# A change to a kernel

A Trainium2 kernel in raw Bass. Each change is traced through the code before it is run; then its result is given, and at the end why.

## The inputs

From the reference program:

~~~python
D_MODEL = 1024
BATCH = 1
SEQ = 256
DEPTH = 2
N_HEADS = 16
HEAD_DIM = D_MODEL // N_HEADS
N_MIXERS = 2
DILATED_GROUPS = ((128, 1), (512, 4), (2048, 16))
N_DIL_GROUPS = len(DILATED_GROUPS)
N_KV_HEADS = 4
Q_PER_KV = N_HEADS // N_KV_HEADS
Q_BLOCK = 128
GRID_W = 64
ROPE_THETA = 10000.0
D_FF = (7 * D_MODEL) // 2
N_EXPERTS = 8
TOP_K = 2
N_MOD = 6
EPS = 1e-6
NEG_INF = -1e30
kernel_name = 'hybrid_dilated_axial_moe_encoder'
_drawn_inputs = setup_inputs
def setup_inputs(seed: int = 0) -> dict:
    key = jax.random.key(seed)
    ks = jax.random.split(key, 18)
    f32 = jnp.float32
    D = D_MODEL
    def nrm(k, shape, fan_in):
        return jax.random.normal(k, shape, f32) * (fan_in ** -0.5)
    return {
        'x': jax.random.normal(ks[0], (BATCH, SEQ, D), f32),
        'c': jax.random.normal(ks[1], (BATCH, D), f32),
        'mod_w': nrm(ks[2], (DEPTH, D, N_MOD * D), D),
        'mod_b': 0.02 * jax.random.normal(ks[3], (DEPTH, N_MOD * D), f32),
        'norm_g': 1.0 + 0.02 * jax.random.normal(ks[4], (DEPTH, 4, D), f32),
        'l0_w_in': nrm(ks[5], (D, N_DIL_GROUPS * 3 * D), D),
        'l0_w_out': nrm(ks[6], (D, D), D),
        'l0_ffn_w_gate': nrm(ks[7], (D, D_FF), D),
        'l0_ffn_w_up': nrm(ks[8], (D, D_FF), D),
        'l0_ffn_w_down': nrm(ks[9], (D_FF, D), D_FF),
        'l1_w_in': nrm(ks[10], (D, D + 2 * N_KV_HEADS * HEAD_DIM), D),
        'l1_q_norm_g': 1.0 + 0.02 * jax.random.normal(ks[11], (HEAD_DIM,), f32),
        'l1_k_norm_g': 1.0 + 0.02 * jax.random.normal(ks[12], (HEAD_DIM,), f32),
        'l1_w_out': nrm(ks[13], (D, D), D),
        'l1_router_w': nrm(ks[14], (D, N_EXPERTS), D),
        'l1_exp_w_gate': nrm(ks[15], (N_EXPERTS, D, D_FF), D),
        'l1_exp_w_up': nrm(ks[16], (N_EXPERTS, D, D_FF), D),
        'l1_exp_w_down': nrm(ks[17], (N_EXPERTS, D_FF, D), D_FF),
    }
def setup_inputs(seed=0):
    import zlib
    import numpy as np
    out = dict(_drawn_inputs(seed))
    spreads = {}
    factors = {'l1_q_norm_g': 3.654, 'l1_k_norm_g': 3.653}
    for name, (base, spread) in spreads.items():
        noise = np.random.default_rng([zlib.crc32(name.encode()), seed]).standard_normal(out[name].shape)
        drawn = base * np.exp(spread * noise) if base else spread * noise
        out[name] = __import__('jax').numpy.asarray(drawn.astype(out[name].dtype))
    for name, factor in factors.items():
        out[name] = (out[name] * factor).astype(out[name].dtype)
    return out
~~~

## The kernel

This version passes the check below. Parts that the changes do not touch are left out, as marked.

~~~python
from contextlib import ExitStack
import numpy as np
import concourse.bass as bass
from concourse import mybir
F32 = mybir.dt.float32
F32R = mybir.dt.float32r
BF16 = mybir.dt.bfloat16
I32 = mybir.dt.int32
ALU = mybir.AluOpType
ACT = mybir.ActivationFunctionType
AX = mybir.AxisListType.X
DGE_RING = 3072
# ... lines 13 to 22 left out
P = 128
D = 1024
T = 256
NT = T // P
# ... lines 27 to 35 left out
NEXTRA = 6
# ... lines 37 to 40 left out
BANK = 512
# ... lines 42 to 51 left out
M_FFN = M_WO0 + 4
NHALF = FF // 256
M_IN1 = M_FFN + 3 * NHALF
# ... lines 55 to 63 left out
FIRST_M = 6
SPILL = ((0, 64), (0, 192), (1, 192), (2, 64), (3, 64), (4, 64), (5, 64), (6, 128), (7, 128))
NS = len(SPILL)
LOOPS = NE + NEXTRA
# ... lines 68 to 74 left out
def sequence():
    steps = [(0, i) for i in range(NF)]
    wide = 0
    for q in range(WIDE + 1, FIRST_M):
# ... lines 79 to 83 left out
    return steps + [(FIRST_M, 0)]
# ... lines 85 to 93 left out
def as_landed():
    whole = set()
    for n, (q, i) in enumerate(SEQ):
# ... lines 97 to 100 left out
def tile_of(q, i):
    n = SEQ.index((q, i)) if q < FIRST_M else NF * q + i
# ... lines 103 to 105 left out
LOOPED = tile_of(FIRST_M, 1)
# ... lines 107 to 113 left out
C_ID, C_ONE, C_UP, C_IOTA, C_DESC, C_EI, C_ORDER, C_SPILL = 0, 128, 256, 384, 512, 520, 528, 536
# ... lines 115 to 119 left out
def constants():
# ... lines 121 to 123 left out
    c[:, C_UP:C_UP + P] = np.triu(np.ones((P, P)), 1)
# ... lines 125 to 132 left out
    for tt in range(NT):
        t = order[tt * P:(tt + 1) * P]
        for n, pos in enumerate((t // GRID_W, t % GRID_W)):
# ... lines 136 to 148 left out
def slope(h):
    return float(np.exp2(np.float32(-8.0 * (h + 1) / NH)))
def build(nc, dram, out):
    ctx = ExitStack()
    with ctx:
        def sb(name, shape, dt=F32):
            return ctx.enter_context(nc.sbuf_tensor(name, shape, dt))
        def sem(name):
            return ctx.enter_context(nc.semaphore(name))
        raw = [sb(f"raw{i}", [P, TILE]) for i in range(RAW)]
        whi = [sb(f"whi{i}", [P, TILE], F32R) for i in range(SPL)]
        wlo = [sb(f"wlo{i}", [P, TILE], F32R) for i in range(SPL)]
        mraw = [sb(f"mraw{i}", [P, D]) for i in range(MRAW)]
        acc = sb("acc", [P, D])
        xs = sb("xs", [P, NT, D])
        xo = sb("xo", [P, NT, D])
        oT = xo[:, :, :].rearrange("p a (b t) -> p (a b) t", t=T)
        ahi = sb("ahi", [P, KC, T], F32R)
        alo = sb("alo", [P, KC, T], F32R)
        gb = sb("gb", [P, D])
        cst = sb("cst", [P, NCONST])
        vcol = sb("vcol", [P, 72])
        bcol = sb("bcol", [P, 96])
        ccol = sb("ccol", [P, KC])
        mcol = sb("mcol", [P, 12, KC])
        acol = sb("acol", [P, 4, KC])
        gcol = sb("gcol", [P, 4, KC])
        ss = sb("ss", [P, 8, NT])
        rms = sb("rms", [P, 8, NT])
        rstd = sb("rstd", [P, 8, NT])
        gq = sb("gq", [P, 2, DH])
        zb = sb("zb", [P, P], BF16)
        arena = sb("arena", [P, 13312])
        rows = arena[:, 11776:12032].rearrange("p (a c) -> p a c", a=2)
        ht = arena[:, 0:KC * T].rearrange("p (k t) -> p k t", k=KC)
        dg = arena[:, 2048:3072]
        quarters = [arena[:, 3 * QKV * b:3 * QKV * (b + 1)] for b in range(2)]
# ... lines 186 to 188 left out
        SB = [b.rearrange("p (r k) -> p r k", r=2) for b in (arena[:, 9216:10240], arena[:, 10240:11264], gb[:, :])]
# ... lines 190 to 202 left out
        hhi = sb("hhi", [P, BANK], F32R)
        hlo = sb("hlo", [P, BANK], F32R)
        yacc = arena[:, 4096:6144].rearrange("p (t c) -> p t c", t=NT)
# ... lines 206 to 212 left out
        hhb = sb("hhb", [P, 4, P], F32R)
# ... lines 214 to 223 left out
        rw = sb("rw", [P, KC, NE])
        tab = sb("tab", [P, NEXTRA + 3, 4])
        cur = sb("cur", [P, 8])
        warm = sb("warm", [P, 1])
        eps = sb("eps", [P, 1])
        idf = sb("idf", [P, 16])
        ids = sb("ids", [1, 16], I32)
        nm = sb("nm", [P, 32])
        den = sb("den", [P, 32])
        rden = sb("rden", [P, 32])
        R = {name: 16 * n for n, name in enumerate((
# ... lines 235 to 248 left out
        ones = cst[:, C_ONE:C_ONE + P]
        upper = cst[:, C_UP:C_UP + P]
        iota = cst[:, C_IOTA:C_IOTA + P]
        ps = ctx.enter_context(nc.psum_tensor("ps", [P, 8 * BANK], F32))
        def bank(b, a=0, z=BANK):
            return ps[:, b * BANK + a:b * BANK + z]
        def half_bank(b, half=0):
            return ps[half * HP:half * HP + HP, b * BANK:(b + 1) * BANK]
# ... lines 257 to 271 left out
        w_used = sem("w_used")
# ... lines 273 to 278 left out
        colsum = sem("colsum")
        mcol_done = sem("mcol_done")
        turned = sem("turned")
        cols = sem("cols")
        c_act = sem("c_act")
        sq_done = sem("sq_done")
        rs_done = sem("rs_done")
        sqrt_done = sem("sqrt_done")
        hroot = sem("hroot")
        acol_done = sem("acol_done")
        xn_done = sem("xn_done")
        xT_done = sem("xT_done")
        ht_done = sem("ht_done")
        htv_done = sem("htv_done")
        first_out = sem("first_out")
        ahi_done = sem("ahi_done")
        alo_done = sem("alo_done")
# ... lines 296 to 298 left out
        gb_done = sem("gb_done")
        post_t = sem("post_t")
        x_new = sem("x_new")
# ... lines 302 to 335 left out
        y_add = sem("y_add")
# ... lines 337 to 359 left out
        first_acc = (acc, gb)
        first_banks = (7, 1)
        first_slots = [raw[SPL + i // 2][:, i % 2 * D:i % 2 * D + D] for i in range(2 * SPL)] + [m[:, :] for m in mraw]
# ... lines 363 to 380 left out
        def store(eng, c):
            eng.wait_ge(x_new, 7 + c // 2)
            for b in range(4):
                at = (c % 2 * 4 + b) * 16
                eng.dma_start(results[c, b], xs[at:at + 16, c // 2, :]).then_inc(stored, 16)
        @block.sync
        def _(sp):
            def raw_free(s, rr):
                if s in WHOLE:
                    sp.wait_ge(w_used, s + 1 + 6 * rr)
# ... lines 391 to 401 left out
            def qkv_tile(s):
                quarter, g, n = s // N_QKV, s % N_QKV // 3, s % 3
                fetch(M_QKV + s, 0, columns(w_in, g * 3 * D + n * D + quarter * 256), (KC, 256))
# ... lines 405 to 424 left out
            for k in range(4):
                fetch(M_WO0 + k, 0, rows_of(dram["l0_w_out"], 256 * k), (2, D))
# ... lines 427 to 429 left out
            def down(h, s, rr):
                fetch(s, rr, rows_of(dram["l0_ffn_w_down"], h * 256), (2, D))
# ... lines 432 to 439 left out
            for n, k in enumerate(IN1):
                fetch(M_IN1 + n, 0, columns(dram["l1_w_in"], 256 * k), (KC, 256))
            for k in range(4):
                fetch(M_WO1 + k, 0, rows_of(dram["l1_w_out"], 256 * k), (2, D))
# ... lines 444 to 462 left out
            def e_down_static(e, i, s):
                for k in range(2):
                    fetch(s + k, 0, dram["l1_exp_w_down"][bass.ds(e, 1), i * 512 + 256 * k:i * 512 + 256 * k + 256, :]
                          .rearrange("a (k p) c -> p (a k) c", p=P), (2, D))
# ... lines 467 to 482 left out
            for n, (q, i) in enumerate(SEQ):
                if (q, i) == (WIDE, 0):
                    sp.wait_ge(routed, 1)
                    for place in range(1, FIRST_M + 1):
# ... lines 487 to 496 left out
            e_gate(chosen[FIRST_M], 1, tile_of(FIRST_M, 1), 0)
            sp.wait_ge(routed, 2)
            loops = sp.value_load(ids[0:1, LOOPS:LOOPS + 1], min_val=1, max_val=NEXTRA + 1)
            with sp.Fori(0, loops) as p:
                e = sp.value_load(ids[0:1, bass.ds(p + FIRST_M, 1)], min_val=0, max_val=NE - 1)
                following = sp.value_load(ids[0:1, bass.ds(p + FIRST_M + 1, 1)], min_val=0, max_val=NE - 1)
                expert_tiles(FIRST_M, e, following, NF * p)
            e = sp.value_load(ids[0:1, bass.ds(loops + FIRST_M, 1)], min_val=0, max_val=NE - 1)
            expert_tiles(FIRST_M, e, None, NF * loops)
# ... lines 506 to 509 left out
        def _(pool):
            def fetch_vector(layer, v):
                for kc in range(KC):
                    waits(pool, mod_used, 48 * layer + 8 * v + kc - MRAW + 1 - 2 * KC)
                    src = dram["mod_w"][layer, kc * P:(kc + 1) * P, bass.ds(v * D, D)]
# ... lines 515 to 519 left out
            for c in range(4):
                for b in range(4):
                    at = (c % 2 * 4 + b) * 16
                    pool.dma_start(xs[at:at + 16, c // 2, :], tokens[c, b]).then_inc(x_ordered, 16)
# ... lines 524 to 528 left out
        def _(act):
            def high(s, rr=0):
                if s in WHOLE:
                    return
                n = split_at(s)
                act.wait_ge(landed[s % RAW], 16 * (s // RAW + 1) + 16 * rr)
# ... lines 535 to 546 stand in the diff
                                   bias=eps[:, 0:1]).then_inc(sqrt_done, 1)
            def modulated(k, split=True):
                act.wait_ge(acol_done, k + 1)
                for q in range(4):
                    if q < 2:
                        act.wait_ge(xT_done, 4 * k + q + 1)
                        for j in range(2):
                            kc = 2 * q + j
                            ins = act.activation(*in_order(k, kc, bank(turned_bank(k, q), j * T, j * T + T)), ACT.Identity,
                                                 bias=shift_of(k)[:, kc:kc + 1], scale=acol[:, k, kc:kc + 1])
# ... lines 557 to 564 left out
            def gate_row(k):
                act.wait_ge(gbp_done, k + 1)
                act.activation(gb[:, :], ps[:, 4 * BANK:6 * BANK], ACT.Copy).then_inc(gb_done, 1)
# ... lines 568 to 572 left out
            for tt in range(NT):
                act.dma_start(xs[:, tt, :], dram["x"][0, tt * P:tt * P + P, :]).then_inc(x_landed, 16)
            for n, name in enumerate(("l1_q_norm_g", "l1_k_norm_g")):
# ... lines 576 to 583 left out
            squares(0, [xs[:, tt, :] for tt in range(NT)])
# ... lines 585 to 592 left out
            def evacuate_qkv(s):
                quarter, g, n = s // N_QKV, s % N_QKV // 3, s % 3
                act.wait_ge(w_used, M_QKV + s + 1)
                src = bank(s % 2)
                if n == 0:
                    waits(act, s_done, 4 * (quarter - 1))
                    ins = act.activation(QT[quarter % 2][:, g, :, :], src, ACT.Copy, scale=float(DH) ** -0.5)
# ... lines 600 to 605 left out
            def exponentials(u):
                act.wait_ge(nm_done, u + 1)
                for r in range(2):
                    ins = act.activation(SB[u % 3][:, r, :], SB[u % 3][:, r, :], ACT.Exp,
                                         bias=nm[:, 2 * u + r:2 * u + r + 1],
                                         accum_out=den[:, 2 * u + r:2 * u + r + 1])
                ins.then_inc(e_done, 1)
            def copy_turned(u):
                act.wait_ge(pt_done, u + 1)
                act.activation(PT[:, u % 2, :, :].rearrange("p r k -> p (r k)"), ps[:, 4 * BANK:6 * BANK],
# ... lines 616 to 649 left out
            def mixer_out(at, m, sub, pairs, split):
                for q in range(split, 4):
                    turned_high(q, pairs - 6 + 2 * q)
                for j in range(3):
                    high(m + j + SPL)
                gate_row(sub)
# ... lines 656 to 662 stand in the diff
            before_channel(0)
            modulated(1)
            high(M_WO0 + 3 + SPL)
            def silu(f, used):
                act.wait_ge(w_used, used)
# ... lines 668 to 672 left out
            def dense_high(f, used):
                act.wait_ge(h_ready, f + 1)
                act.wait_ge(w_used, used)
# ... lines 676 to 688 left out
            dense_high(NHALF - 1, M_IN1 - 1)
            high(M_IN1 - 2 + SPL)
            gate_row(1)
            squares_out(3, 1, M_IN1)
            before_channel(1)
            modulated(2)
            high(M_IN1 - 1 + SPL)
            def copy_heads(n):
                act.wait_ge(pt_done, 16 + n + 1)
                q, src = TURNED[n], bank(4 + n % 2)
                if q < 4:
                    ins = act.activation(QT1[:, 2 * q:2 * q + 2, :], src, ACT.Copy, scale=float(DH) ** -0.5)
# ... lines 701 to 703 left out
            for n, k in enumerate(IN1):
# ... lines 705 to 707 left out
                if n == 5:
                    act.activation(warm[:, :], ones[:, 0:1], ACT.Exp)
                    copy_heads(2)
                act.wait_ge(w_used, M_IN1 + n + 1)
                if k < 5:
                    if n:
                        act.wait_ge(rope, 2 + (n - 1) * ROPE_TILE)
                    act.activation(t2[:, 0].rearrange("p t h d -> p (t h d)"), bank(n % 2), ACT.Square)
                act.activation(qkv[:, :, k * 256:k * 256 + 256], bank(n % 2).rearrange("p (t c) -> p t c", t=NT),
                               ACT.Copy).then_inc(in1_evac, 1)
                high(M_IN1 + n + SPL)
                if k < 5:
                    act.wait_ge(rope, 3 + n * ROPE_TILE)
                    act.activation(hs1[:, 0, k], hs1[:, 1, k], ACT.Sqrt).then_inc(hroot, 1)
# ... lines 722 to 726 left out
            for t in range(20):
                if t < 16:
                    u = t
                    act.wait_ge(nm_done, 16 + u + 1)
                    for r in range(2):
                        ins = act.activation(P1[:, u % 3, r * T:r * T + T], bank(2 * (u % 2) + r, 0, T), ACT.Exp,
                                             bias=nm[:, 2 * u + r:2 * u + r + 1],
                                             accum_out=den[:, 2 * u + r:2 * u + r + 1])
# ... lines 735 to 751 left out
            def evacuate_gather(dst, hi, n, b, unit, earlier):
                act.wait_ge(gath, unit)
                waits(act, glo_done, earlier)
                for kc in range(KC):
                    ins = act.activation(dst[:, kc, :], ps[:, b * BANK + kc * n:b * BANK + (kc + 1) * n], ACT.Identity,
                                         bias=shift_of(3)[:, kc:kc + 1], scale=acol[:, 3, kc:kc + 1])
# ... lines 758 to 761 left out
            def gathered_part(q, b, kcs):
# ... lines 763 to 766 left out
                for kc in kcs:
                    ins = act.activation(xg[:, kc, :], ps[:, b * BANK + kc * P:b * BANK + (kc + 1) * P], ACT.Identity,
                                         bias=shift_of(3)[:, kc:kc + 1], scale=acol[:, 3, kc:kc + 1])
# ... lines 770 to 778 left out
            def evacuate_gathers(q, b, p=0):
                same = q == FIRST_M + 1
                evacuate_gather(xg, None if same else ahi[:, :, 0:P], P, b, gathers(q) + p + 1, splits(q) + p)
            def step(q, i, before, rr=0, tiles=6, aside=None, early=None, left=None, gathered=None):
                s, kind = tile_of(q, i), PASSES[q]
                high(s + SPL, rr)
                if left is not None:
                    act.wait_ge(w_used, s)
# ... lines 787 to 798 left out
                if q == WIDE:
                    act.wait_ge(w_used, s + 2)
# ... lines 801 to 806 left out
                if q == WIDE:
                    act.wait_ge(w_used, s + 4)
                    act.activation(sb_u, bank(3), ACT.Copy).then_inc(ub_copied, 1)
                elif kind == "S":
                    act.wait_ge(w_used, s + 4)
# ... lines 812 to 822 left out
            def high_again(p, s, rr):
                act.wait_ge(w_used, s + 4 + 6 * rr)
                act.activation(ahi[:, :, 0:P], xg, ACT.Copy).then_inc(ghi_done, 1)
            def expert_pass(q, p=0, final=False):
# ... lines 827 to 833 left out
                if final:
                    hidden_high(NHALF + steps_a(q) + NF - 1 + rr)
                    gate_row(3)
                    act.wait_ge(w_used, tile_of(q + 1, 0) + 2 + 6 * rr)
                else:
                    step(q + 1, 0, (q, NF - 1), rr)
                    act.wait_ge(w_used, tile_of(q + 1, 1) + 6 * rr)
                act.activation(ye, ps[:, 0:2 * BANK], ACT.Copy).then_inc(ye_done, 1)
            gathered_whole(0, 4)
            act.activation(warm[:, :], ones[:, 0:1], ACT.Silu)
            for n, (q, i) in enumerate(SEQ):
# ... lines 845 to 851 left out
                elif i == 5 and q == FIRST_M - 1:
                    gathered = FIRST_M
                left = SEQ[n - 2] if n >= 2 and SEQ[n - 2][1] == NF - 1 and SEQ[n - 2][0] != WIDE else None
                step(q, i, SEQ[n - 1] if n else None, 0, 6 if n else 4, None, early, left, gathered)
            act.wait_ge(w_used, tile_of(FIRST_M, 1))
            act.activation(ye[0:HP, 0:BANK], half_bank(0, 0), ACT.Copy)
            act.activation(ye[HP:P, BANK:2 * BANK], half_bank(0, 1), ACT.Copy).then_inc(ye_done, 1)
            act.wait_ge(routed, 2)
            loops = act.value_load(ids[0:1, LOOPS:LOOPS + 1], min_val=1, max_val=NEXTRA + 1)
            with act.Fori(0, loops) as p:
# ... lines 862 to 868 stand in the diff
        def _(pe):
            def ready(s, rr=0):
                pe.wait_ge(lo_done, split_at(s) + 1 + 6 * rr)
            def products(dst, stat, mov, start, stop, last=False, weights_still=False):
                pe.matmul(dst, stat[0], mov[0], start=start, stop=False, skip_group_check=True)
# ... lines 874 to 884 left out
            def tokens_by_columns(b, s, rr=0, stage=None):
# ... lines 886 to 893 left out
                ins.then_inc(w_used, 1)
            def columns_by_tokens(b, s, rr=0, stage=None):
# ... lines 896 to 902 left out
                ins.then_inc(w_used, 1)
            def transpose_stream(k, src_ready):
                for tt in range(NT):
                    src_ready(tt)
                    for q in range(4):
                        for j in range(2):
                            kc = 2 * q + j
                            ins = pe.transpose(bank(turned_bank(k, q), (2 * j + tt) * P, (2 * j + tt + 1) * P),
                                               xo[:, tt, kc * P:(kc + 1) * P], ident)
                        if tt == NT - 1:
                            ins.then_inc(xT_done, 1)
            def column_sums(V, b=7):
                pe.wait_ge(mod_used, 8 * V + 8 - 2 * KC)
                waits(pe, mcol_done, V)
                for kc in range(KC):
                    ins = pe.matmul(bank(b, kc, kc + 1), acc[:, kc * P:(kc + 1) * P], ones[:, 0:1], start=True, stop=True)
# ... lines 919 to 930 left out
            def first_steps_sums(V):
                pe.wait_ge(first_used, len(BY_STEPS[0]) + (len(BY_STEPS[1]) if V else 0))
                for j in range(KC):
                    ins = pe.matmul(bank(first_banks[V], j, j + 1), first_acc[V][:, j * P:(j + 1) * P], ones[:, 0:1],
                                    start=not BY_SUMS[V], stop=True, skip_group_check=True)
                ins.then_inc(colsum, 1)
            def spread_gate(sub):
                pe.wait_ge(dg_done, sub + 1)
                for kc in range(KC):
                    ins = pe.matmul(ps[:, 4 * BANK + kc * P:4 * BANK + (kc + 1) * P], ones, dg[:, kc * P:(kc + 1) * P],
# ... lines 941 to 948 left out
            def through_boundary(sub):
                c = 2 * sub + 1
                idle_products(6, ((sq_done, 2 * c + 1), (sq_done, 2 * c + 2), (rs_done, 2 * c + 2),
                                  (post_t, 2 * sub + 1), (post_t, 2 * sub + 2), (x_new, 2 * sub + 1)), 3)
                idle_products(6, ((x_new, 2 * sub + 2), (sq_done, 2 * c + 3)), 1)
# ... lines 954 to 965 left out
            def out_part(k, m, sub, j, tt):
                if tt == 0:
                    pe.wait_ge(alo_done, 4 * k + j + 1)
                    ready(m + j)
                    if j == 3:
                        spread_gate(sub)
                for n in range(2):
                    for kk in range(2):
                        kc = 2 * j + kk
                        ins = products(bank(2 * tt + n), act_T(kc, tt * P, tt * P + P),
                                       weights(m + j, kk * D + n * BANK, kk * D + n * BANK + BANK),
                                       kc == 0, kc == KC - 1, tt == NT - 1 and n == 1 and kk == 1)
                if tt == NT - 1:
                    ins.then_inc(w_used, 1)
                elif j == 3:
                    ins.then_inc(first_out, 1)
            def mixer_out(k, m, sub, done):
# ... lines 983 to 1068 left out
            def down_tile(f, s, rr, last=False):
                pe.wait_ge(hlo_done, f + 1)
                ready(s, rr)
                for tt in range(NT):
# ... lines 1073 to 1078 left out
                    if last and tt == 0:
                        ins.then_inc(first_out, 1)
                ins.then_inc(w_used, 1)
# ... lines 1082 to 1212 left out
            def tile_products(s, rr, high, low, before_tail=None):
# ... lines 1214 to 1223 left out
                ins.then_inc(w_used, 1)
            def tail_ahead(s, high, low, tail_high, tail_low):
# ... lines 1226 to 1238 left out
                ins.then_inc(w_used, 1)
# ... lines 1240 to 1255 left out
            def gate_beside_up(q, b, s, k):
                landed_whole(s)
                landed_whole(s + 1)
                for kk in range(4):
                    kc = 4 * k + kk
                    for half in range(2):
# ... lines 1262 to 1264 left out
                        if kk == 3:
                            ins.then_inc(w_used, 1)
            def down_halves(i, s, k):
# ... lines 1268 to 1274 left out
                ins.then_inc(w_used, 1)
# ... lines 1276 to 1318 left out
            def scatter(q, tt, b, p=0, after_first=True):
# ... lines 1320 to 1324 left out
                if tt and after_first:
                    pe.wait_ge(y_add, 4 * (q - 2 + p) + 3)
# ... lines 1327 to 1339 left out
            def step(q, i, before, p=0, middle=None, n=0):
# ... lines 1341 to 1357 left out
                if q == WIDE:
# ... lines 1359 to 1361 left out
                    pe.wait_ge(y_add, 1 + 4 * ((i + 1) // 2))
# ... lines 1363 to 1383 left out
            def gather_next(q, p=0):
                if q:
                    pe.wait_ge(y_add, 4 * (q - 1 + p) + 1)
# ... lines 1387 to 1396 left out
            def middle_of(q, i, p=0, final=False):
# ... lines 1398 to 1409 left out
                if i == 5:
                    return lambda: (turn_gates(q, 6), gather_next(q) if q == FIRST_M - 1 else None)
# ... lines 1412 to 1425 left out
            for n, (q, i) in enumerate(SEQ):
                step(q, i, SEQ[n - 1] if n else None, 0, middle_of(q, i), n)
            pe.wait_ge(routed, 2)
            loops = pe.value_load(ids[0:1, LOOPS:LOOPS + 1], min_val=1, max_val=NEXTRA + 1)
            with pe.Fori(0, loops) as p:
                expert_pass(FIRST_M, p)
            expert_pass(FIRST_M, loops, True)
            pe.wait_ge(y_add, 4 * (FIRST_M - 1 + loops) + 1)
            scatter(FIRST_M + 1, 0, 2, loops)
            pe.wait_ge(gb_done, 4)
            scatter(FIRST_M + 1, 1, 4, loops, False)
        @block.vector
        def _(dve):
            def low(s, rr=0):
# ... lines 1440 to 1443 left out
                if n >= SPL:
                    waits(dve, w_used, split_before(s) + 1 + 6 * rr)
                dve.tensor_tensor(wlo[n % SPL][:, :], raw[s % RAW][:, :], whi[n % SPL][:, :].bitcast(F32),
                                  ALU.subtract).then_inc(lo_done, 1)
            def mod_tile(V, kc):
# ... lines 1449 to 1451 left out
                if kc == 0:
                    waits(dve, colsum, V)
                    dve.tensor_scalar(acc[:, :], src, c, None, ALU.mult).then_inc(mod_used, 1)
                else:
                    dve.wait_ge(mod_used, 8 * V + kc - 2 * KC)
                    dve.scalar_tensor_tensor(acc[:, :], src, c, acc[:, :], ALU.mult, ALU.add).then_inc(mod_used, 1)
            def first_steps(V):
                for n, kc in enumerate(BY_STEPS[V]):
# ... lines 1460 to 1464 left out
                    if n == 0:
                        dve.tensor_scalar(sums, src, c, None, ALU.mult).then_inc(first_used, 1)
                    else:
                        dve.wait_ge(first_used, len(BY_STEPS[0]) * V + n)
                        dve.scalar_tensor_tensor(sums, src, c, sums, ALU.mult, ALU.add).then_inc(first_used, 1)
            def mod_store(V, b=7):
                dve.wait_ge(colsum, V + 1)
                dve.tensor_tensor(mcol[:, bass.ds(V, 1), :].rearrange("p a k -> p (a k)"), bank(b, 0, KC),
                                  bcol[:, bass.ds(V * KC, KC)], ALU.add).then_inc(mcol_done, 1)
            def root(c, tt):
                dve.wait_ge(sqrt_done, 2 * c + tt + 1)
                dve.reciprocal(rstd[:, c, tt:tt + 1], rms[:, c, tt:tt + 1]).then_inc(rs_done, 1)
                dve.wait_ge(rs_done, 2 * c + tt + 1)
            def modulation(k):
                dve.wait_ge(mcol_done, k // 2 * 6 + k % 2 * 3 + 2)
                dve.scalar_tensor_tensor(acol[:, k, :], scale_of(k), 1.0, norm_of(k, 0), ALU.add,
                                         ALU.mult).then_inc(acol_done, 1)
            def normalise(c, n):
                for tt in range(NT):
                    root(c, tt)
                    dve.tensor_scalar(xo[:, tt, :], xs[:, tt, :], rstd[:, c, tt:tt + 1], None,
                                      ALU.mult).then_inc(xn_done, 1)
            def modulated(k):
                dve.wait_ge(acol_done, k + 1)
                for q in (2, 3):
                    dve.wait_ge(xT_done, 4 * k + q + 1)
                    for j in range(2):
                        kc = 2 * q + j
                        ins = dve.tensor_scalar(*in_order(k, kc, bank(turned_bank(k, q), j * T, j * T + T)),
                                                acol[:, k, kc:kc + 1], shift_of(k)[:, kc:kc + 1], ALU.mult, ALU.add)
# ... lines 1495 to 1499 left out
                                      ahi[:, 2 * q:2 * q + 2, :].bitcast(F32), ALU.subtract).then_inc(alo_done, 1)
            def diagonals(sub):
                dve.wait_ge(mcol_done, sub // 2 * 6 + sub % 2 * 3 + 3)
                dve.tensor_tensor(gcol[:, sub, :], gate_of(sub), norm_of(sub, 1), ALU.mult).then_inc(gcol_done, 1)
                dve.wait_ge(gcol_done, sub + 1)
# ... lines 1505 to 1520 stand in the diff
            dve.wait_ge(c_act, 1)
            first_steps(0)
            normalise(0, 0)
            dve.wait_ge(turned, 1)
            dve.tensor_copy(vcol[:, 0:64], bank(4, 0, 64))
            dve.tensor_copy(bcol[:, :], bank(4, 128, 224)).then_inc(cols, 1)
# ... lines 1527 to 1539 left out
            def distances(u):
# ... lines 1541 to 1544 left out
                for r in range(2):
                    dve.scalar_tensor_tensor(SB[u % 3][:, r, :], cst[:, at:at + SEEN], -slope(4 * quarter + 2 * jp + r),
                                             bank(2 + r), ALU.mult, ALU.add).then_inc(sb_done, 1)
                dve.wait_ge(sb_done, 2 * u + 2)
                dve.tensor_reduce(nm[:, 2 * u:2 * u + 2], SB[u % 3], AX, ALU.max, negate=True).then_inc(nm_done, 1)
            def divide(u):
# ... lines 1551 to 1553 left out
                for r in range(2):
                    ins = dve.tensor_scalar(SB[u % 3][:, r, :], SB[u % 3][:, r, :], rden[:, 2 * u + r:2 * u + r + 1],
                                            None, ALU.mult)
# ... lines 1557 to 1582 left out
            divide(14)
            distances(15)
            divide(15)
            def mixer_out(k, m, c, sub, split):
                for q in range(split, 4):
                    turned_low(k, q)
# ... lines 1589 to 1595 stand in the diff
            modulated(1)
            low_stationary(2)
            low(M_WO0 + 3 + SPL)
            diagonals(1)
            def hidden(f, used):
                dve.wait_ge(silu_done, f + 1)
                dve.wait_ge(w_used, used)
                dve.tensor_tensor(hsb, sgl, bank(5), ALU.mult).then_inc(h_ready, 1)
# ... lines 1604 to 1623 left out
            low(M_FFN + 1 + SPL)
            with dve.Fori(0, (NHALF - 2) // 4) as i:
                for k in range(4):
                    V = V_FFN + 2 * i + k // 2
                    dense_step(4 * i + k + 1, M_FFN + 2 + 3 * k, 2 * i, V, range(6, KC) if k % 2 else range(6))
                    if k % 2:
# ... lines 1630 to 1636 stand in the diff
            low(M_IN1 - 1 + SPL)
            step = [0]
            def chain(ins):
                step[0] += 1
                ins.then_inc(rope, 1)
                dve.wait_ge(rope, step[0])
            for tt in range(NT):
                for n in range(2):
# ... lines 1645 to 1647 left out
                    dve.tensor_tensor(cg[:, tt, n, :], gq[:, n, :], cst[:, C_COS + tt * DH:C_COS + tt * DH + DH], ALU.mult)
                    for c in range(2):
                        ins = dve.tensor_tensor(so[:, :, c, :], g[:, :, 1 - c, :], sn[:, :, c, :], ALU.mult)
            chain(ins)
            for at_n, k in enumerate(IN1):
                if k < 5:
# ... lines 1654 to 1656 left out
                    chain(dve.tensor_reduce(hs1[:, 2, k], t2[:, 0], AX, ALU.add))
                    chain(dve.tensor_scalar(hs1[:, 1, k], hs1[:, 2, k], 1.0 / DH, EPS, ALU.mult, ALU.add))
                    low(M_IN1 + at_n + SPL)
                if k < 5:
                    dve.wait_ge(hroot, at_n + 1)
                    chain(dve.reciprocal(hs1[:, 2, k], hs1[:, 0, k]))
                    chain(dve.tensor_tensor(qk, qk, hs1[:, 2, k].unsqueeze(3).broadcast_to([P, NT, 4, DH]), ALU.mult))
                    for b in range(2):
                        for c in range(2):
                            at, frm = (2 * b + c) * q4, (2 * b + 1 - c) * q4
                            ins = dve.tensor_tensor(
                                t2[:, 1, :, :, at:at + q4], qk[:, :, :, frm:frm + q4],
                                sg_[:, :, n, at:at + q4].unsqueeze(2).broadcast_to([P, NT, 4, q4]), ALU.mult)
                    chain(ins)
                    chain(dve.tensor_tensor(qk, qk, cg[:, :, n, :].unsqueeze(2).broadcast_to([P, NT, 4, DH]), ALU.mult))
                    if n == 0:
                        dst = t1[:, :, k * 256:k * 256 + 256].rearrange("p t (h d) -> p t h d", d=DH)
                        chain(dve.tensor_tensor(dst, qk, t2[:, 1], ALU.add))
                    else:
                        dst = t1[:, :, D:D + 2 * NKV * DH].rearrange("p t (h c d) -> p t h c d", h=NKV, c=2)
                        for c in range(2):
                            ins = dve.tensor_tensor(dst[:, :, :, c, :], qk, t2[:, 1], ALU.add)
                        chain(ins)
            assert step[0] == ROPE_END, step
            for t in range(19):
                if t < 16:
                    u = t
                    dve.wait_ge(s_done, 16 + u + 1)
                    src = ps[:, 2 * (u % 2) * BANK:2 * (u % 2) * BANK + 2 * BANK].rearrange("p (r c) -> p r c", r=2)
                    dve.tensor_reduce(nm[:, 2 * u:2 * u + 2], src[:, :, 0:T], AX, ALU.max, negate=True).then_inc(nm_done, 1)
                if 1 <= t <= 16:
# ... lines 1688 to 1691 left out
                    for r in range(2):
                        pr = P1[:, u % 3, r * T:r * T + T]
                        ins = dve.tensor_scalar(pr, pr, rden[:, 2 * u + r:2 * u + r + 1], None, ALU.mult)
                    ins.then_inc(pn_done, 1)
                if 2 <= t <= 17:
# ... lines 1697 to 1700 left out
                    if u == 3:
                        low(M_IN1 + N_IN1 - 1 + SPL)
# ... lines 1703 to 1727 left out
            routing(dve.tensor_copy(r3("L"), ps[:, 2 * BANK:4 * BANK].rearrange("p (t c) -> p t c", t=NT)[:, :, 0:NE]))
            for src, mx, fx, oh in (("L", R_M1, R_F, "oh1"), ("l2", R_M2, R_F2, "oh2")):
                routing(dve.tensor_reduce(per_tile(mx), r3(src), AX, ALU.max))
                routing(dve.tensor_tensor(r3("eq"), r3(src), spread(per_tile(mx)), ALU.is_equal))
                routing(dve.tensor_tensor(r3("cand"), r3("eq"), over_tiles(desc), ALU.mult))
                routing(dve.tensor_reduce(per_tile(fx), r3("cand"), AX, ALU.max))
                routing(dve.tensor_tensor(r3(oh), over_tiles(desc), spread(per_tile(fx)), ALU.is_equal))
                if oh == "oh1":
                    routing(dve.scalar_tensor_tensor(rt[:, R["l2"]:R["l2"] + 16], rt[:, R["oh1"]:R["oh1"] + 16], -BIG,
                                                     rt[:, R["L"]:R["L"] + 16], ALU.mult, ALU.add))
            routing(dve.tensor_tensor(r3("mask"), r3("oh1"), r3("oh2"), ALU.add))
# ... lines 1739 to 1742 left out
            routing(dve.scalar_tensor_tensor(rt[:, R["rank"]:R["rank"] + 16], bank(5, NE, 3 * NE), 1.0,
                                             rt[:, R["mask"]:R["mask"] + 16], ALU.add, ALU.mult))
            routing(dve.tensor_scalar(rt[:, R["rank"]:R["rank"] + 16], rt[:, R["rank"]:R["rank"] + 16], -1.0, None, ALU.add))
            slots([rt[:, R["rank"] + tt * NE:R["rank"] + tt * NE + 1] for tt in range(NT)])
            low(M_WO1 + 3 + SPL)
            dve.tensor_tensor(fold, ident[:, 0:HP], ident[:, HP:P], ALU.add).then_inc(fold_done, 1)
# ... lines 1749 to 1830 left out
            def add_scattered(q, tt, b, p=0):
                u = q - 2 + p
                dve.wait_ge(y_add, 1 + 4 * u + 2 * tt)
                for n in range(2):
                    dve.wait_ge(scat, 4 * u + 2 * tt + n + 1)
                    part_y = yacc[:, tt, n * BANK:n * BANK + BANK]
                    dve.tensor_tensor(part_y, part_y, bank(b + n), ALU.add).then_inc(y_add, 1)
# ... lines 1838 to 1872 left out
            def choose_slots(q):
# ... lines 1874 to 1876 left out
                elif q == FIRST_M:
# ... lines 1878 to 1894 left out
            def add_wide(w, b, total, at):
                for n in range(2):
                    part_y = total[:, n * BANK:n * BANK + BANK]
                    if w:
                        dve.wait_ge(yb_add, 4 * (w - 1) + at + n + 1)
                        ins = dve.tensor_tensor(part_y, part_y, bank(b + n), ALU.add)
# ... lines 1901 to 1903 left out
            def step(q, i, before, p=0, tiles=6, aside=None, post=None):
                s, kind, rr = tile_of(q, i), PASSES[q], NF * p
                if before is not None and has_b(PASSES[before[0]]):
                    n = steps_b(*before) + 1
                    dve.wait_ge(sb_silu, n)
                    dve.tensor_tensor(sb_h, sb_s, gates_turned(1), ALU.mult).then_inc(hb_done, 1)
# ... lines 1910 to 1926 left out
                for j in range(3, tiles):
# ... lines 1928 to 1932 left out
                    if wide_out:
                        dve.wait_ge(w_used, s + 6)
# ... lines 1935 to 1960 left out
            def aside_of(q, i):
                if (q, i) in asides:
                    return asides[q, i]
                if q in (0, WIDE, FIRST_M):
# ... lines 1965 to 1970 left out
            dve.memset(yacc, 0.0).then_inc(y_add, 1)
            for n, (q, i) in enumerate(SEQ):
                post = (lambda: gathered_low(FIRST_M)) if (q, i) == (FIRST_M - 1, 6) else None
                step(q, i, SEQ[n - 1] if n else None, 0, 6 if n else 4, aside_of(q, i), post)
            dve.wait_ge(routed, 2)
            loops = dve.value_load(ids[0:1, LOOPS:LOOPS + 1], min_val=1, max_val=NEXTRA + 1)
            with dve.Fori(0, loops) as p:
                expert_pass(FIRST_M, p)
# ... lines 1979 to 1985 stand in the diff
def kernel(**inputs):
    import concourse.bacc as bacc
    from concourse.bass_utils import run_bass_kernel_spmd
    nc = bacc.Bacc("TRN2", target_bir_lowering=False, num_devices=1, dynamic_dma_scratch_size=DGE_RING)
    arrays = {name: np.ascontiguousarray(inputs[name]) for name in _INS}
# ... lines 1991 to 1993 left out
    out = nc.dram_tensor("out", (1, T, D), F32, kind="ExternalOutput").ap()
# ... lines 1995 to 1997 left out
~~~

## The check

Each version is built for the chip and then run in the instruction-level simulator with its race detector on. The run must end, and the outputs must be finite and agree with the reference within bounds. A version can fail by a data race, a semaphore race, a deadlock, NaN or inf, wrong values, a read of memory that it has not written, or a refusal by the build. The simulator fills memory that was never written with NaN and refuses most reads of bytes that still belong to an earlier tile. The race detector takes semaphore waits and drains, with what follows from them, as order. Queue order serves between TensorE's matmuls and transposes, except in the row-tile case below; on another engine it does not order a compute instruction's write after an earlier compute instruction's read, whatever the distance. It also counts as data races, when nothing orders them, two engines on one PSUM bank and 32-partition quadrant, reads included; two matmuls from different row tiles of one tiling mode into one bank and quadrant; and two Pool instructions in which different Q7 cores both read or both write the same 16 partitions, the cores being counted from each operand's start partition. A wait on an engine's compute instruction covers its earlier compute instructions. Most reads of SBUF or PSUM bytes last written under another tensor's name are refused, padding included.

## Change 1, to the kernel above

~~~diff
--- before.py
+++ after.py
@@ -535,12 +535,12 @@
                 waits(act, hi_used, n - SPL + 1 + 6 * rr)
                 waits(act, lo_done, n - SPL + 1 + 6 * rr)
                 act.activation(whi[n % SPL][:, :], raw[s % RAW][:, :], ACT.Copy).then_inc(hi_done, 1)
-            def squares(c, srcs, wait_for=None):
+            def squares(c, srcs, wait_for=None, out=lambda tt: xo[:, tt, :]):
                 act.activation(warm[:, :], ones[:, 0:1], ACT.Sqrt)
                 for tt in range(NT):
                     if wait_for:
                         act.wait_ge(*wait_for[tt])
-                    act.activation(xo[:, tt, :], srcs[tt], ACT.Square, scale=float(D) ** -0.5,
+                    act.activation(out(tt), srcs[tt], ACT.Square, scale=float(D) ** -0.5,
                                    accum_out=ss[:, c, tt:tt + 1]).then_inc(sq_done, 1)
                     act.wait_ge(sq_done, 2 * c + tt + 1)
                     act.activation(rms[:, c, tt:tt + 1], ss[:, c, tt:tt + 1], ACT.Sqrt,
@@ -656,7 +656,7 @@
                 squares_out(1 + 4 * (sub // 2), sub, m + 4)
             def squares_out(c, sub, used):
                 squares(c, [ps[:, 2 * tt * BANK:2 * (tt + 1) * BANK] for tt in range(NT)],
-                        [(first_out, sub + 1), (w_used, used)])
+                        [(first_out, sub + 1), (w_used, used)], lambda tt: dg)
             def before_channel(sub):
                 squares(2 + 2 * sub, [xs[:, tt, :] for tt in range(NT)], [(x_new, 2 * sub + tt + 1) for tt in range(NT)])
             mixer_out(1, M_WO0, 0, 8, 3)
@@ -862,7 +862,7 @@
                 expert_pass(FIRST_M, p)
             expert_pass(FIRST_M, loops, True)
             squares(7, [yacc[:, tt, :] for tt in range(NT)],
-                    [(y_add, 4 * (FIRST_M + loops) - 1), (y_add, 4 * (FIRST_M + loops) + 1)])
+                    [(y_add, 4 * (FIRST_M + loops) - 1), (y_add, 4 * (FIRST_M + loops) + 1)], lambda tt: dg)
             for c in (1, 3):
                 store(act, c)
         @block.tensor
@@ -1505,16 +1505,17 @@
                 for kc in range(KC):
                     ins = dve.tensor_scalar(dg[:, kc * P:(kc + 1) * P], ident, gcol[:, sub, kc:kc + 1], None, ALU.mult)
                 ins.then_inc(dg_done, 1)
-            def residual(c, sub, ys):
+            def residual(c, sub, ys, out):
                 dve.wait_ge(gb_done, sub + 1)
                 if sub == 0:
                     dve.wait_ge(x_ordered, ORDERED)
                 for tt in range(NT):
+                    dve.wait_ge(*out[tt])
+                    dve.tensor_tensor(xo[:, tt, :], ys[tt], gb[:, :], ALU.mult).then_inc(post_t, 1)
                     root(c, tt)
-                    dve.scalar_tensor_tensor(xo[:, tt, :], ys[tt], rstd[:, c, tt:tt + 1], gb[:, :], ALU.mult,
-                                             ALU.mult).then_inc(post_t, 1)
                     dve.wait_ge(post_t, 2 * sub + tt + 1)
-                    dve.tensor_tensor(xs[:, tt, :], xs[:, tt, :], xo[:, tt, :], ALU.add).then_inc(x_new, 1)
+                    dve.scalar_tensor_tensor(xs[:, tt, :], xo[:, tt, :], rstd[:, c, tt:tt + 1], xs[:, tt, :], ALU.mult,
+                                             ALU.add).then_inc(x_new, 1)
             y_banks = [ps[:, 2 * tt * BANK:2 * (tt + 1) * BANK] for tt in range(NT)]
             dve.memset(eps[:, :], EPS)
             dve.memset(zb[:, :], 0.0).then_inc(zeroed, 1)
@@ -1589,7 +1590,7 @@
                 diagonals(sub)
                 for j in range(3):
                     low(m + j + SPL)
-                residual(c, sub, y_banks)
+                residual(c, sub, y_banks, [(first_out, sub + 1), (w_used, m + 4)])
             modulation(1)
             mixer_out(1, M_WO0, 1, 0, 3)
             normalise(2, 1)
@@ -1630,7 +1631,7 @@
                         mod_store(V)
             dense_step(NHALF - 1, M_FFN + 3 * NHALF - 4, 0, last=True)
             modulation(2)
-            residual(3, 1, y_banks)
+            residual(3, 1, y_banks, [(first_out, 2), (w_used, M_IN1)])
             normalise(4, 2)
             modulated(2)
             low_stationary(3)
@@ -1979,7 +1980,8 @@
             expert_pass(FIRST_M, loops, True)
             for tt in range(NT):
                 add_scattered(FIRST_M + 1, tt, 2 + 2 * tt, loops)
-            residual(7, 3, [yacc[:, tt, :] for tt in range(NT)])
+            residual(7, 3, [yacc[:, tt, :] for tt in range(NT)],
+                     [(y_add, 4 * (FIRST_M + loops) - 1), (y_add, 4 * (FIRST_M + loops) + 1)])
 _INS = ["x", "c", "mod_w", "mod_b", "norm_g", "l0_w_in", "l0_w_out", "l0_ffn_w_gate", "l0_ffn_w_up", "l0_ffn_w_down",
         "l1_w_in", "l1_q_norm_g", "l1_k_norm_g", "l1_w_out", "l1_router_w", "l1_exp_w_gate", "l1_exp_w_up",
         "l1_exp_w_down"]
~~~

### Trace

1. The diff, hunk by hunk.
- `squares`: new argument `out`, default `xo[:, tt, :]`; the Square's throwaway output goes to `out(tt)`.
- `squares_out`: passes `lambda tt: dg`. `dg` is `arena[:, 2048:3072]`. Sources are PSUM banks 0-1 (tt 0) and 2-3 (tt 1).
- `squares(7, ...)`: the same redirection to `dg`; source `yacc` in SBUF.
- `residual`: new argument `out`. Per tile: a wait on `out[tt]`, a `tensor_tensor` of `ys[tt]` and `gb` into `xo` (increments `post_t`), `root`, the `post_t` wait, then one `scalar_tensor_tensor` into `xs` (increments `x_new`).
- VectorE `mixer_out`: `out` is `(first_out, sub + 1)`, `(w_used, m + 4)`.
- `residual(3, 1, ...)`: `out` is `(first_out, 2)`, `(w_used, M_IN1)`.
- `residual(7, 3, ...)`: `out` is the two `y_add` counts that ScalarE already uses.

2. Counts. Each tile still increments `post_t`, `x_new`, `rs_done`, `sq_done` and `sqrt_done` once. For sub 0, c = 1: `post_t` goes 1, 2 and is waited at 1, 2; `root` waits `sqrt_done` 3, 4. For sub 3, c = 7: `post_t` 7, 8; `sqrt_done` 15, 16; `x_new` reaches 8, and `store` waits `7 + c // 2`, which is 7 or 8. The counts agree.

3. Can the new waits hang? `first_out` reaches 1 in `out_part` at `j == 3`, tt 0 of the first mixer, 2 in `down_tile` with `last`, and 3 in the second mixer. `w_used` reaches `m + 4` at `j == 3`, tt 1. In the mixers these need `alo_done`, `lo_done` and `dg_done`, which VectorE issues in `turned_low`, `low` and `diagonals` ahead of `residual`. `through_boundary` waits in the order `sq_done` 3, 4, `rs_done` 4, `post_t` 1, 2, `x_new` 1; `post_t` now comes earlier, and TensorE reaches these waits after it has raised `w_used` by the look of the name, though the call site is left out. No cycle shows in the printed lines.

4. What ordered VectorE's read of `ys[tt]` before? The old order was `root(c, tt)` first, with `dve.wait_ge(sqrt_done, 2 * c + tt + 1)`, then the read of `ys[tt]`. On ScalarE the Sqrt that raises `sqrt_done` follows `act.wait_ge(sq_done, 2 * c + tt + 1)`, so the Square that reads `srcs[tt]` had finished. VectorE read the banks strictly after ScalarE.

5. What orders it now? For sub 0, tt 0:
- ScalarE: `gate_row(0)` copies banks 4-5 to `gb` and raises `gb_done` to 1; then `squares_out(1, 0, M_WO0 + 4)` issues the warm Sqrt, waits `first_out` ≥ 1 and runs the Square over `ps[:, 0:2*BANK]`.
- VectorE: waits `gb_done` ≥ 1, `x_ordered`, `first_out` ≥ 1, then runs `tensor_tensor(xo[:, 0, :], ys[0], gb[:, :], ALU.mult)` with `ys[0]` = `ps[:, 0:2*BANK]`.
Does the `gb_done` wait cover the Square? It covers ScalarE's earlier instructions only, and the Square comes after `gate_row`. Does ScalarE wait for `post_t`? `squares` has waits on `first_out`, `w_used` and `sq_done` only. VectorE's first wait on `sqrt_done` 3 now stands after its read. Both engines are released by the same `first_out` increment and read banks 0 and 1 on all four quadrants with no semaphore between them.

6. Do two reads count? The check names two engines on one PSUM bank and quadrant as a race, reads included. The Trainium skill, "PSUM — Partial Sum Buffer", states that a ScalarE read against a VectorE read of one bank and quadrant raises the collision error and that colliding readers mostly get wrong data. The missing order is a matter of the waits, so it holds on every schedule: a data race on banks 0-1 at the first `residual`.

7. The second tile. ScalarE waits `w_used` ≥ `M_WO0 + 4` and squares banks 2-3. VectorE has by then waited `sqrt_done` 3, which covers the Square of tt 0 only; it waits the same `w_used` count and reads banks 2-3. The same conflict recurs. It repeats for sub 1 (`gate_row(1)`, `squares_out(3, 1, M_IN1)` against `residual(3, 1, ...)`) and for sub 2 with c = 5.

8. The last call, c = 7. `yacc` is in SBUF, where these two readers, ScalarE and VectorE, do not conflict. VectorE's own adds into `yacc` are covered by the new `y_add` waits: the memset gives 1, and `add_scattered(FIRST_M + 1, tt, ..., loops)` has u = 5 + loops, leaving `y_add` at 1 + 4u + 2 = 23 + 4·loops after tt 0 and 25 + 4·loops after tt 1. The waits are `4 * (6 + loops) - 1` = 23 + 4·loops and 25 + 4·loops. They match.

9. ScalarE's writes to `dg`. TensorE reads `dg` in `spread_gate(sub)`; ScalarE has waited `gbp_done` ≥ sub + 1 in `gate_row` before each `squares_out` and before `squares(7, ...)`. The increment of `gbp_done` is left out; `first_out`, raised by a later matmul in `out_part`, also covers those reads for the mixers. The two Squares into `dg` are separated by the `sq_done` wait. The next `diagonals` write follows `root(c, 1)`, which covers the second Square. Other views of `arena` columns 2048-3071 are partly left out and are not judged.

10. `xo` and `xs`. With the Square redirected, VectorE alone writes `xo[:, tt, :]` in `residual`. In the mixers `xo` is also `oT`, whose readers `turned_high` and `turned_low` feed the matmuls behind `first_out`, through `alo_done`. The fused update reads `xo` after the `post_t` wait and `rstd` after the `rs_done` wait in `root`. `before_channel` overwrites `xo[:, tt, :]` after `x_new`, which the fused instruction raises on completion.

11. Values and operands. The old form was xs + (y·rstd)·gb, the new one (y·gb)·rstd + xs; they differ by rounding. The `tensor_tensor` has one PSUM input and one SBUF input, within the limit of one PSUM tensor input for VectorE. `dg` is `[128, 1024]` fp32, the shape of `xo[:, tt, :]`. Nothing is allocated.

12. Weighing. The build should accept the change, the counts balance and the arithmetic is equivalent. Moving the read of `ys[tt]` ahead of `root` removes the only wait that kept VectorE off the banks that ScalarE squares. The forecast is a data race, a PSUM bank conflict between the Square and the new `tensor_tensor` on banks 0-1, met at the first `residual` of layer 0 and ahead of any wrong value.

Verdict before the run: it fails with a data race (chance of passing: 4 in 100).

### Result

The version failed with a data race.

~~~text
PsumBankConflict: PSUM bank conflict (core 0): Activation READ(ps) and the earlier DVE READ(ps) both use PSUM bank 0, partitions 0-31, and nothing orders them: the earlier instruction is DVE instruction #222 and engine Activation is only synchronized with DVE instructions through #219.
Prior Instruction I-13150 : DVE TensorTensor wait:S[first_out]>=1 out=[dt.float32@xo_set:[[2048, 128], [1, 1024]]] in=[dt.float32@ps_set:[[4096, 128], [1, 1024]], dt.float32@gb_set:[[1024, 128], [1, 1024]]] op=AluOpType.mult  update:S[post_t]++1
Current Instruction I-2499 : ACT Activation wait:S[first_out]>=1 out=[dt.float32@arena_set+2048:[[13312, 128], [1, 1024]], dt.float32@ss_set+2:[[16, 128], [1, 1]]] in=[dt.float32@ps_set:[[4096, 128], [1, 1024]], 0, 0.03125, 0] func=ActivationFunctionType.Square  update:S[sq_done]++1
~~~

## Trying a fix

Step 5 found this fault: DVE #222 is `tensor_tensor` on `ys[0]`, I-2499 the `Square`; both wait only `first_out` ≥ 1, meeting on bank 0, partitions 0-31. Activation is ordered only through DVE #219. Both PSUM `residual` calls need `sq_done` waits.

~~~diff
--- before.py
+++ after.py
@@ -1591,5 +1591,5 @@
                 for j in range(3):
                     low(m + j + SPL)
-                residual(c, sub, y_banks, [(first_out, sub + 1), (w_used, m + 4)])
+                residual(c, sub, y_banks, [(sq_done, 2 * c + 1), (sq_done, 2 * c + 2)])
             modulation(1)
             mixer_out(1, M_WO0, 1, 0, 3)
@@ -1632,5 +1632,5 @@
             dense_step(NHALF - 1, M_FFN + 3 * NHALF - 4, 0, last=True)
             modulation(2)
-            residual(3, 1, y_banks, [(first_out, 2), (w_used, M_IN1)])
+            residual(3, 1, y_banks, [(sq_done, 7), (sq_done, 8)])
             normalise(4, 2)
             modulated(2)
~~~

`sq_done` at `2 * c + tt + 1` puts each gate product after the Square of its banks, and through ScalarE's own waits after the matmuls. The product still precedes `root`, and the call on `yacc` keeps its `y_add` waits. The old `root` already depended on the same Squares, so no cycle is added. The remaining risk is a left-out view of `arena` that meets the Square's writes to `dg`; passing is likely. Chance of passing: 88 in 100.

The patched version passed the check.

The run confirms that the `sq_done` waits order all the PSUM reads in `residual`, the later calls included, and that counts, values and the `dg` writes pass; the patched version was not run on a chip. The patch cures the fault. It gives up the product's overlap with the Square of its own tile; the product still precedes `root`, and the `yacc` call keeps its `y_add` waits. The forecast's `arena` risk was a guess at left-out lines.

## Why change 1 failed

The rule is the check's: two engines on one PSUM bank and quadrant race, reads included. The Trainium skill, "PSUM — Partial Sum Buffer", agrees, and a chip would be harmed: overlapping ScalarE and VectorE reads raise the collision error and mostly return wrong data (not run on a chip here). Before the change, the `sqrt_done` wait in `root` stood ahead of the read, and that Sqrt follows ScalarE's own `sq_done` wait.

The trace in hindsight. The forecast was right, by the real cause. Steps 5 and 6 decided it and hold. Step 3 rested on a guess about the call site of `through_boundary`, step 9 on the left-out increment of `gbp_done` (it left the unprinted views of `arena` unjudged), step 10 on the left-out bodies of `turned_high` and `turned_low`. The failing run settles that the build accepts the change and that no fault was reported before the first `residual`; it did not reach the conflicts of step 7. The patched version ran to the end and passed, which bears out the counts of steps 2 and 8, the writes to `dg` and the values of step 11.

To carry over. When a read of a PSUM bank is moved ahead of a wait to overlap with another engine, list what that wait ordered: a wait on the producer's semaphore alone lets ScalarE and VectorE read the same bank and quadrant together, which is a conflict even between two reads.
